# A change to a kernel

A Trainium2 kernel in raw Bass. Each change is traced through the code before it is run; then its result is given, and at the end why.

## The inputs

From the reference program:

~~~python
D_MODEL = 1024
BATCH = 1
SEQ = 256
DEPTH = 2
HEAD_DIM = 64
ATT_HEADS = (D_MODEL // 2) // HEAD_DIM
ATT_WIDTH = ATT_HEADS * HEAD_DIM
DILATED_BRANCHES = ((128, 1), (512, 4), (2048, 16))
ATT_BLOCK = 128
CONV_WIDTH = D_MODEL // 4
CONV_K = 3
GLA_HEADS = 4
GLA_VAL_WIDTH = D_MODEL // 4
GLA_KEY_WIDTH = GLA_VAL_WIDTH // 2
GLA_DV = GLA_VAL_WIDTH // GLA_HEADS
GLA_DK = GLA_KEY_WIDTH // GLA_HEADS
GLA_GATE_RANK = 16
GLA_GATE_TAU = 16.0
GLA_CHUNK = 32
MIX_WIDTH = ATT_WIDTH + CONV_WIDTH + GLA_VAL_WIDTH
IN_WIDTHS = (ATT_WIDTH, ATT_WIDTH, ATT_WIDTH,
             CONV_WIDTH, CONV_WIDTH, CONV_WIDTH,
             GLA_KEY_WIDTH, GLA_KEY_WIDTH,
             GLA_VAL_WIDTH, GLA_VAL_WIDTH,
             GLA_GATE_RANK)
IN_TOTAL = sum(IN_WIDTHS)
D_FF_DENSE = 2816
N_EXPERTS = 8
TOP_K = 2
D_FF_EXPERT = 3584
ROPE_THETA = 10000.0
EPS = 1e-6
NEG = -1e30
kernel_name = "hybrid_dilated_conv_gla_moe_trunk"
_drawn_inputs = setup_inputs
def setup_inputs(seed: int = 0) -> dict:
    key = jax.random.key(seed)
    ks = jax.random.split(key, 20)
    n_dense = (DEPTH + 1) // 2
    n_moe = DEPTH // 2
    nrm = jax.random.normal
    f32 = jnp.float32
    return {
        "x": nrm(ks[0], (BATCH, SEQ, D_MODEL), f32),
        "mix_norm": 1.0 + 0.02 * nrm(ks[1], (DEPTH, D_MODEL), f32),
        "w_in": nrm(ks[2], (DEPTH, D_MODEL, IN_TOTAL), f32) * D_MODEL ** -0.5,
        "w_gate_lr": nrm(ks[3], (DEPTH, GLA_GATE_RANK, GLA_KEY_WIDTH), f32) * GLA_GATE_RANK ** -0.5,
        "b_gate_lr": 0.1 * nrm(ks[4], (DEPTH, GLA_KEY_WIDTH), f32),
        "conv_w": nrm(ks[5], (DEPTH, CONV_K, CONV_WIDTH), f32) * CONV_K ** -0.5,
        "gla_norm": 1.0 + 0.02 * nrm(ks[6], (DEPTH, GLA_VAL_WIDTH), f32),
        "w_out": nrm(ks[7], (DEPTH, MIX_WIDTH, D_MODEL), f32) * MIX_WIDTH ** -0.5,
        "ffn_norm": 1.0 + 0.02 * nrm(ks[8], (DEPTH, D_MODEL), f32),
        "dense_w_gate": nrm(ks[9], (n_dense, D_MODEL, D_FF_DENSE), f32) * D_MODEL ** -0.5,
        "dense_w_up": nrm(ks[10], (n_dense, D_MODEL, D_FF_DENSE), f32) * D_MODEL ** -0.5,
        "dense_w_down": nrm(ks[11], (n_dense, D_FF_DENSE, D_MODEL), f32) * D_FF_DENSE ** -0.5,
        "router": nrm(ks[12], (n_moe, D_MODEL, N_EXPERTS), f32) * D_MODEL ** -0.5,
        "exp_w_gate": nrm(ks[13], (n_moe, N_EXPERTS, D_MODEL, D_FF_EXPERT), f32) * D_MODEL ** -0.5,
        "exp_w_up": nrm(ks[14], (n_moe, N_EXPERTS, D_MODEL, D_FF_EXPERT), f32) * D_MODEL ** -0.5,
        "exp_w_down": nrm(ks[15], (n_moe, N_EXPERTS, D_FF_EXPERT, D_MODEL), f32) * D_FF_EXPERT ** -0.5,
        "final_norm": 1.0 + 0.02 * nrm(ks[16], (D_MODEL,), f32),
    }
def setup_inputs(seed=0):
    import zlib
    import numpy as np
    out = dict(_drawn_inputs(seed))
    spreads = {}
    factors = {'gla_norm': 3.219, 'final_norm': 2.866}
    for name, (base, spread) in spreads.items():
        noise = np.random.default_rng([zlib.crc32(name.encode()), seed]).standard_normal(out[name].shape)
        drawn = base * np.exp(spread * noise) if base else spread * noise
        out[name] = __import__('jax').numpy.asarray(drawn.astype(out[name].dtype))
    for name, factor in factors.items():
        out[name] = (out[name] * factor).astype(out[name].dtype)
    return out
~~~

## The kernel

This version passes the check below. Parts that the changes do not touch are left out, as marked.

~~~python
from contextlib import ExitStack
import numpy as np
import concourse.bass as bass
from concourse import mybir
F32 = mybir.dt.float32
F32R = mybir.dt.float32r
I32 = mybir.dt.int32
U32 = mybir.dt.uint32
U8 = mybir.dt.uint8
ALU = mybir.AluOpType
ACT = mybir.ActivationFunctionType
AX_X = mybir.AxisListType.X
P = 128
D = 1024
SEQ = 256
TT = SEQ // P
KT = D // P
DEPTH = 2
EPS = 1e-6
# ... lines 20 to 29 left out
F_DENSE = 2816
N_EXP = 8
F_EXP = 3584
FB = 256
UNIT = 2048
RAW = 6
SPLIT = 3
MIX_UNITS = 16
DENSE_BLOCKS = F_DENSE // FB
EXP_BLOCKS = F_EXP // FB
DENSE_UNITS = 3 * DENSE_BLOCKS
EXP_UNITS = 3 * EXP_BLOCKS
BASE_MIX = (0, MIX_UNITS + DENSE_UNITS)
BASE_DENSE = MIX_UNITS
BASE_MOE = 2 * MIX_UNITS + DENSE_UNITS
LAST = EXP_BLOCKS - 1
EXP_LAPS = EXP_UNITS // RAW
# ... lines 47 to 52 stand in the diff
C_ROPE = C_LNC + 3 * P
C_E8 = C_ROPE + 2 * TT * HD
C_ALL = C_E8 + 8
# ... lines 56 to 66 left out
    for window, step in BRANCHES:
# ... lines 68 to 79 left out
    for n, half in enumerate(LEVELS[1:]):
# ... lines 81 to 85 left out
def build(nc, x, stream, w_z, w_gate, conv_w, gla_gain, gains, router, consts, masks, out):
    with ExitStack() as ctx:
        def sb(name, shape, dt=F32):
            return ctx.enter_context(nc.sbuf_tensor(name, shape, dt))
        def sem(name):
            return ctx.enter_context(nc.semaphore(name))
        ps = ctx.enter_context(nc.psum_tensor("ps", [P, 8, 512], F32))
        raw = sb("raw", [P, RAW, UNIT])
        w_hi = sb("w_hi", [P, SPLIT, UNIT], F32R)
        w_lo = sb("w_lo", [P, SPLIT, UNIT], F32R)
        h = sb("h", [P, TT, D])
        xT_hi = sb("xT_hi", [P, KT, SEQ], F32R)
# ... lines 98 to 108 left out
        cst = sb("cst", [P, C_ALL])
        msk = sb("msk", [P, len(LEVELS), P], U8)
        gain = sb("gain", [P, D])
        gate_x = sb("gate_x", [P, 2, FB])
        act_x = sb("act_x", [P, 2, FB])
        aT_hi = sb("aT_hi", [P, 2, 2, P], F32R)
        aT_lo = sb("aT_lo", [P, 2, 2, P], F32R)
        wz = sb("wz", [P, KT, RANK])
        wz_hi = sb("wz_hi", [P, KT, RANK], F32R)
        wz_lo = sb("wz_lo", [P, KT, RANK], F32R)
        wg = sb("wg", [RANK + 1, P])
# ... lines 120 to 126 stand in the diff
        den = sb("den", [P, TT, HEADS])
        rden = sb("rden", [P, TT, HEADS])
# ... lines 129 to 136 left out
        w_slot = sb("w_slot", [P, 1])
# ... lines 138 to 147 left out
        hn = big[:, 0:2048].rearrange("p (t d) -> p t d", t=TT)
# ... lines 149 to 162 left out
        def over_big(name, shape, at):
            return nc.alloc_sbuf_tensor_at(name, shape, F32R, offset=big_at + 4 * at)
# ... lines 165 to 170 stand in the diff
        z_log = work[:, 256:512].rearrange("p (t f) -> p t f", t=TT)
        log_a = work[:, 512:768].rearrange("p (t f) -> p t f", t=TT)
        probs = (small[:, 0:3 * P], small[:, 3 * P:6 * P], gain[:, 0:3 * P])
# ... lines 174 to 188 left out
        tw = small[:, 116:124].rearrange("p (t e) -> p t e", t=TT)
        flag = small[:, 124:132]
# ... lines 191 to 197 stand in the diff
        sq_act, hn_done, hnT_ps, hnT_hi, hnT_lo = (sem(n) for n in ("sq_act", "hn_done", "hnT_ps", "hnT_hi", "hnT_lo"))
        gain_used, first_tile, res_done = sem("gain_used"), sem("first_tile"), sem("res_done")
        wz_h, wz_l, zT_ps, zT_cp, zl_ps = (sem(n) for n in ("wz_h", "wz_l", "zT_ps", "zT_cp", "zl_ps"))
        zlog_done, loga_done, b_ps, b_cp = (sem(n) for n in ("zlog_done", "loga_done", "b_ps", "b_cp"))
        rope_mul, rope_add, qT_ps, kT_ps, qT_cp, kT_cp = (sem(n) for n in ("rope_mul", "rope_add", "qT_ps", "kT_ps", "qT_cp", "kT_cp"))
        v_cp, f_cp, t_cp = sem("v_cp"), sem("f_cp"), sem("t_cp")
# ... lines 204 to 209 left out
        class FfnSems:
            def __init__(self, name):
# ... lines 212 to 214 left out
                self.aT_ps = sem(f"{name}_aT_ps")
                self.aT_hi = sem(f"{name}_aT_hi")
                self.aT_lo = sem(f"{name}_aT_lo")
        fd, fm = FfnSems("dense"), FfnSems("moe")
        rt_h, rt_l, lgT_ps, lgT_cp, lg_ps, lg_exp_in, lg_exp, chosen_done, pos_ps, route_done, tok_h, tok_l = (
            sem(n) for n in ("rt_h", "rt_l", "lgT_ps", "lgT_cp", "lg_ps", "lg_exp_in", "lg_exp", "chosen_done", "pos_ps", "route_done", "tok_h", "tok_l"))
# ... lines 221 to 226 stand in the diff
                sp.wait_ge(lo_done, d * RAW + (n - RAW + 1))
            row = d * RAW + n if row is None else row
            src = stream[row] if isinstance(row, int) else stream[bass.ds(row, 1)].rearrange("a p c -> (a p) c")
            sp.dma_start(raw[:, n % RAW, :], src).then_inc(landed[n % RAW], 16)
        def hi_unit(act, n, d=0):
            act.wait_ge(landed[n % RAW], (d + (n // RAW + 1)) * 16)
            if n >= SPLIT:
                act.wait_ge(unit_used, d * RAW + (n - SPLIT + 1))
            nc.scalar.activation(w_hi[:, n % SPLIT, :], raw[:, n % RAW, :], ACT.Copy).then_inc(hi_done, 1)
        def lo_unit(dve, n, d=0):
            dve.wait_ge(hi_done, d * RAW + (n + 1))
            nc.vector.tensor_tensor(w_lo[:, n % SPLIT, :], raw[:, n % RAW, :], w_hi[:, n % SPLIT, :].bitcast(F32),
                                    ALU.subtract).then_inc(lo_done, 1)
        PASSES = ((0, 0), (1, 0), (0, 1))
        ALL_EXP = N_EXP * EXP_UNITS // RAW
        def w(n, part, a, b):
            return (w_hi, w_lo)[part][:, n % SPLIT, a:b]
        def used(eng, n, d=0):
            eng.wait_ge(unit_used, d * RAW + n)
# ... lines 246 to 255 stand in the diff
            with sp.Fori(0, DENSE_UNITS // RAW) as i:
                for j in range(RAW):
# ... lines 258 to 271 left out
            with sp.If(n_over > 0):
                with sp.Fori(0, n_over) as k:
# ... lines 274 to 277 left out
                    with sp.Fori(0, EXP_BLOCKS // 2 - 1) as i:
                        for j, at in enumerate((3, 4, 2, 6, 7, 5)):
                            load_unit(sp, BASE_MOE + 2 + j, d + i, row=e * EXP_UNITS + i * RAW + (BASE_MOE + at))
# ... lines 281 to 289 stand in the diff
            def link(ins):
                chain[0] += 1
                ins.then_inc(pool_chain, 1)
                pool.wait_ge(pool_chain, chain[0])
            pool.dma_start(wz[:, :, :], w_z[0]).then_inc(in_wz, 16)
            pool.dma_start(wg[:, :], w_gate[0]).then_inc(in_wz, 16)
# ... lines 296 to 330 left out
        def _(act):
            chain = [0]
            def link(ins):
                chain[0] += 1
                ins.then_inc(act_chain, 1)
# ... lines 336 to 370 stand in the diff
                    act.wait_ge(pool_chain, 1)
                copy(zT[0:RANK, :], ps[0:RANK, 7, 0:SEQ]).then_inc(zT_cp, 1)
# ... lines 373 to 444 left out
                for f in range(2):
                    copy(mixT_hi[:, 6 + f, :], ps[:, 5 + f, 0:SEQ], gg[:, L, f:f + 1]).then_inc(oT_hi, 1)
            def ffn_block(S, tiles, B, par, n, d=0):
                for t in range(tiles):
                    s = t if tiles == 2 else par
                    if t < tiles - 1:
                        act.wait_ge(S.gu_first, B + 1)
# ... lines 452 to 461 stand in the diff
                act.wait_ge(ga_ps, e + 1)
                copy(gath[:, 0, :], ps[:, 2, :]).then_inc(ga_act, 1)
# ... lines 464 to 468 left out
            def expert_out(e, n, d):
                used(act, n, d)
                act.wait_ge(slot_cp, 3 * (e + 1))
                copy(ys_hi[:, :], ps[:, 0:2, :].rearrange("p a d -> p (a d)"), w_slot[:, 0:1]).then_inc(y_hi, 1)
            def expert(e, q, d, before, follow):
                n = BASE_MOE
                for b in range(EXP_BLOCKS):
                    B, m = e * EXP_BLOCKS + b, n + 4 + 3 * b
                    more = follow or b < LAST
                    if b == 0 and before:
                        expert_out(e - 1, n + 2, d)
                    hi_unit(act, m if more else m - 2, d)
                    ffn_aT(fm, 1, B, b % 2)
                    if follow or b < LAST - 1:
                        hi_unit(act, m + 1, d)
                    if more:
                        ffn_block(fm, 1, B + 1, 1 - b % 2, m, d)
                    if follow or b < LAST - 1:
                        hi_unit(act, m + 2, d)
                    if b == 7 and follow:
                        gathered(e + 1)
                    if b == 9 and follow:
                        gather_hi(e + 1, 1 - q)
# ... lines 492 to 502 left out
            with act.Fori(0, (DENSE_BLOCKS - 1) // 2) as i:
                for p in range(2):
                    B = i * 2 + p
                    m = n0 + 4 + 3 * p
                    hi_unit(act, m, i)
                    ffn_aT(fd, 2, B, p)
# ... lines 509 to 522 stand in the diff
            gathered(0)
            gather_hi(0, 0)
            first_block_out(0, BASE_MOE, 0)
            expert(0, 0, 0, False, True)
            with act.Fori(0, N_EXP // 2 - 1) as i:
# ... lines 528 to 537 stand in the diff
                    d = k * EXP_LAPS + ALL_EXP
                    hi_unit(act, BASE_MOE, d)
                    hi_unit(act, BASE_MOE + 1, d)
                    gathered(e)
                    gather_hi(e, 0)
# ... lines 543 to 549 stand in the diff
            def link(ins):
                chain[0] += 1
                ins.then_inc(dve_chain, 1)
                dve.wait_ge(dve_chain, chain[0])
            def rsqrt_mean(src, n, width, y):
                t = nwt[:, 0:n]
                link(nc.vector.tensor_scalar(src, src, 1.0 / width, EPS, ALU.mult, ALU.add))
                link(nc.vector.tensor_scalar(y.bitcast(I32), src.bitcast(I32), -0.5, RSQRT_BITS, ALU.mult, ALU.add))
                for _ in range(3):
# ... lines 559 to 611 stand in the diff
                t2 = rope_t2[:, :, :].rearrange("p t (h d) -> p t h d", h=HEADS)
# ... lines 613 to 617 left out
                nc.vector.tensor_tensor(t2[:, :, :, half:HD], x[:, :, :, 0:half], s[:, :, :, half:HD],
                                        ALU.mult).then_inc(rope_mul, 1)
            def mixer(L):
# ... lines 621 to 634 stand in the diff
                rope_mults(0)
# ... lines 636 to 748 left out
                for f in range(2):
                    dve.wait_ge(oT_hi, 2 * L + f + 1)
                    nc.vector.scalar_tensor_tensor(out=mixT_lo[:, 6 + f, :], in0=ps[:, 5 + f, 0:SEQ],
                                                   scalar=gg[:, L, f:f + 1], in1=mixT_hi[:, 6 + f, :].bitcast(F32),
                                                   op0=ALU.mult, op1=ALU.subtract).then_inc(oT_lo, 1)
            def ffn_block(S, tiles, B, par, n, d=0):
                for t in range(tiles):
# ... lines 756 to 765 stand in the diff
                    src = ps[:, 6 + par, 0:FB].rearrange("p (f q) -> p f q", f=2)
                nc.vector.tensor_tensor(dst, src, hi.bitcast(F32), ALU.subtract).then_inc(S.aT_lo, 1)
            def dispatch(e, over):
                for t in range(TT):
                    s = slot[:, t, e:e + 1] if isinstance(e, int) else slot[:, t, bass.ds(e, 1)]
                    ins = nc.vector.tensor_scalar(disp[:, t, :], iota, 128.0 if over else 0.0, s, ALU.add, ALU.is_equal)
# ... lines 772 to 787 left out
            def expert_out(e):
                dve.wait_ge(y_hi, e + 1)
                nc.vector.scalar_tensor_tensor(out=ys_lo[:, :], in0=ps[:, 0:2, :].rearrange("p a d -> p (a d)"),
                                               scalar=w_slot[:, 0:1], in1=ys_hi[:, :].bitcast(F32), op0=ALU.mult,
                                               op1=ALU.subtract).then_inc(y_lo, 1)
            def scatter_add(e, t):
                dve.wait_ge(sc_ps, e * 2 + (t + 1))
                for half in range(2):
                    ins = nc.vector.tensor_tensor(h[:, t, half * 512:(half + 1) * 512], h[:, t, half * 512:(half + 1) * 512],
                                                  ps[:, 2 + half, :], ALU.add)
                ins.then_inc(sc_add, 1)
# ... lines 799 to 834 left out
            with dve.Fori(0, (DENSE_BLOCKS - 1) // 2) as i:
                for p in range(2):
                    B = i * 2 + p
                    m = n0 + 4 + 3 * p
                    lo_unit(dve, m, i)
                    ffn_aT(fd, 2, B, p)
# ... lines 841 to 848 stand in the diff
            nc.vector.tensor_tensor(rt_lo[:, :, :], rt[:, :, :], rt_hi[:, :, :].bitcast(F32), ALU.subtract).then_inc(rt_l, 1)
            norm(3, BASE_MOE, BASE_MOE + 1)
            dve.wait_ge(tok_h, 1)
            nc.vector.tensor_tensor(tok_lo[:, :, :], hn[:, :, :], tok_hi[:, :, :].bitcast(F32), ALU.subtract).then_inc(tok_l, 1)
            dve.wait_ge(lgT_ps, 1)
            nc.vector.tensor_copy(lgT, ps[0:N_EXP, 7, 0:SEQ]).then_inc(lgT_cp, 1)
# ... lines 855 to 858 left out
            for t in range(TT):
                ins = nc.vector.max_index(ix8[:, t, :], mx8[:, t, :], lg[:, t, :])
# ... lines 861 to 897 left out
            expert(0, 0, 0, False, True)
            with dve.Fori(0, N_EXP // 2 - 1) as i:
# ... lines 900 to 913 stand in the diff
                    d = k * EXP_LAPS + ALL_EXP
# ... lines 915 to 921 left out
                    expert(e, 0, d, False, False)
                    expert_out(e)
# ... lines 924 to 959 stand in the diff
                    for xp, wp in PASSES:
                        last = nc.tensor.matmul(dst, (hi, lo)[wp][:, k, :], (xT_hi, xT_lo)[xp][:, k, :],
# ... lines 962 to 1064 left out
            def mixer(L):
# ... lines 1066 to 1117 left out
                def run(count):
                    for _ in range(count):
                        next(pieces)
# ... lines 1121 to 1148 left out
                pe.wait_ge(o_done, L + 1)
                for f in range(2):
# ... lines 1151 to 1156 stand in the diff
                    if slots_of is not None:
                        pe.wait_ge(ga_lo, slots_of * 2 + (half + 1))
# ... lines 1159 to 1174 left out
            def act_T(S, tiles, B, par):
                pe.wait_ge(S.mul, (B + 1) * tiles)
                for t in range(tiles):
                    s = t if tiles == 2 else par
                    for f in range(2):
# ... lines 1180 to 1208 stand in the diff
                    pe.wait_ge(slot_cp, e * 3)
                for half in range(2):
# ... lines 1211 to 1231 left out
            def scatter(e, t):
                if t == 0:
                    pe.wait_ge(y_hi, e + 1)
                    pe.wait_ge(y_lo, e + 1)
                else:
                    pe.wait_ge(sc_add, e * 2 + 1)
                for half in range(2):
                    for part, src in enumerate((ys_hi, ys_lo)):
# ... lines 1240 to 1246 stand in the diff
                        gu = gate_up(fm, 1, B + 1, 1 - p, m, d, wait_mul=b > 0 or before, q=q)
                    elif follow:
                        gu = gate_up(fm, 1, B + 1, 1 - p, m, d, slots_of=e + 1, q=1 - q)
                    else:
                        gu = iter(())
# ... lines 1252 to 1263 left out
                    if b == 9 and follow:
                        gather_T(e + 1)
# ... lines 1266 to 1290 stand in the diff
            narrow(ps[0:N_EXP, 7, 0:SEQ], rt_hi, rt_lo).then_inc(lgT_ps, 1)
            pe.wait_ge(lgT_cp, 1)
# ... lines 1293 to 1304 left out
            with pe.Fori(0, N_EXP // 2 - 1) as i:
                for q in range(2):
# ... lines 1307 to 1317 stand in the diff
                    ex = pe.value_load(over_i[0:1, bass.ds(k + 1, 1)], min_val=0, max_val=N_EXP - 1)
                    d = k * EXP_LAPS + ALL_EXP
                    pe.wait_ge(sc_add, e * 2)
                    alone(e, d)
                    pe.wait_ge(y_hi, e)
# ... lines 1323 to 1335 left out
        gu = np.stack([g.reshape(D, nb, FB), u.reshape(D, nb, FB)], 2).reshape(D, nb * 2 * FB)
        gu = by_unit(gu, 2 * FB).reshape(nb, 2, P, UNIT)
# ... lines 1338 to 1344 left out
        gu = np.stack([g.reshape(D, nb, FB), u.reshape(D, nb, FB)], 2).reshape(D, nb * 2 * FB)
        gu = by_unit(gu, 2 * FB).reshape(nb, 2, P, UNIT)
# ... lines 1347 to 1349 left out
    for L in range(DEPTH):
# ... lines 1351 to 1357 left out
    consts, masks = shape_constants()
# ... lines 1359 to 1379 left out
~~~

## The check

Each version is built for the chip and then run in the instruction-level simulator with its race detector on. The run must end, and the outputs must be finite and agree with the reference within bounds. A version can fail by a data race, a semaphore race, a deadlock, NaN or inf, wrong values, a read of memory that it has not written, or a refusal by the build. The simulator fills memory that was never written with NaN and refuses most reads of bytes that still belong to an earlier tile. The race detector takes semaphore waits and drains, with what follows from them, as order. Queue order serves between TensorE's matmuls and transposes, except in the row-tile case below; on another engine it does not order a compute instruction's write after an earlier compute instruction's read, whatever the distance. It also counts as data races, when nothing orders them, two engines on one PSUM bank and 32-partition quadrant, reads included; two matmuls from different row tiles of one tiling mode into one bank and quadrant; and two Pool instructions in which different Q7 cores both read or both write the same 16 partitions, the cores being counted from each operand's start partition. A wait on an engine's compute instruction covers its earlier compute instructions. Most reads of SBUF or PSUM bytes last written under another tensor's name are refused, padding included.

## Change 1, to the kernel above

~~~diff
--- before.py
+++ after.py
@@ -47,6 +47,7 @@
 ALL_UNITS = BASE_MOE + N_EXP * EXP_UNITS
 assert DENSE_BLOCKS % 2 == 1 and EXP_BLOCKS % 2 == 0 and EXP_UNITS % RAW == 0
 RSQRT_BITS = float(0x5F3759DF)
+RS_K = -(0.5 ** (1.0 / 3.0))
 LEVELS = (128, 64, 32, 16, 8, 4, 2, 1)
 C_ID, C_TRI, C_ONES, C_STRI, C_IOTA = 0, 128, 256, 384, 512
 C_LNC = 640
@@ -120,7 +121,7 @@
         zT = sb("zT", [RANK + 1, SEQ])
         cw = sb("cw", [P, DEPTH, 2, 3])
         gg = sb("gg", [P, DEPTH, 2])
-        ss = sb("ss", [P, TT])
+        ss = sb("ss", [P, TT, 2])
         rs = sb("rs", [P, 8])
         nwt = sb("nwt", [P, 8])
         nmx = sb("nmx", [P, TT, HEADS])
@@ -165,6 +166,8 @@
         ys_hi = over_big("ys_hi", [P, D], 2 * D)
         ys_lo = over_big("ys_lo", [P, D], 3 * D)
         slotT = over_big("slotT", [P, SEQ], 4 * D)
+        end_aT_hi = over_big("end_aT_hi", [P, 2, 2, P], 7 * D)
+        end_aT_lo = over_big("end_aT_lo", [P, 2, 2, P], 7 * D + 512)
         qe = work[:, D:2 * D].rearrange("p (l t) -> p l t", l=8)
         o_sb = work[:, 0:D].rearrange("p (t n) -> p t n", t=TT)
         z_abs = work[:, 0:256].rearrange("p (t f) -> p t f", t=TT)
@@ -191,7 +194,9 @@
         cum = small[:, 132:140]
         sel = small[:, 140:148]
         lgT = small[0:N_EXP, 256:512]
-        in_x, in_gain0, in_cst, in_mask, in_small, in_gain, in_wz = (sem(n) for n in ("in_x", "in_gain0", "in_cst", "in_mask", "in_small", "in_gain", "in_wz"))
+        in_x0, in_x1, in_gain0, in_ident, in_cst, in_mask, in_small, in_gain, in_wz = (
+            sem(n) for n in ("in_x0", "in_x1", "in_gain0", "in_ident", "in_cst", "in_mask", "in_small", "in_gain", "in_wz"))
+        first_in, first_hi, first_lo = sem("first_in"), sem("first_hi"), sem("first_lo")
         landed = [sem(f"landed{i}") for i in range(RAW)]
         hi_done, lo_done, unit_used = sem("hi_done"), sem("lo_done"), sem("unit_used")
         dve_chain, act_chain, pool_chain = sem("dve_chain"), sem("act_chain"), sem("pool_chain")
@@ -221,6 +226,7 @@
         disp_done, ga_ps, ga_act, ga_dve, gaT_ps, ga_hi, ga_lo, slot_ps, slot_cp, y_hi, y_lo = (
             sem(n) for n in ("disp_done", "ga_ps", "ga_act", "ga_dve", "gaT_ps", "ga_hi", "ga_lo", "slot_ps", "slot_cp", "y_hi", "y_lo"))
         sc_ps, sc_add = sem("sc_ps"), sem("sc_add")
+        end_half, end_hi, end_lo, end_ps, over_done = (sem(n) for n in ("end_half", "end_hi", "end_lo", "end_ps", "over_done"))
         fin_done, out_sem = sem("fin_done"), sem("out_sem")
         def load_unit(sp, n, d=0, row=None):
             if n >= RAW:
@@ -246,10 +252,15 @@
         block = ctx.enter_context(nc.Block())
         @block.sync
         def _(sp):
-            sp.dma_start(h[:, :, :], x.rearrange("a (t p) d -> p (a t) d", p=P)).then_inc(in_x, 16)
+            sp.dma_start(h[:, 0, :], x[0, 0:P, :]).then_inc(in_x0, 16)
+            sp.dma_start(cst[:, 0:P], consts[:, 0:P]).then_inc(in_ident, 16)
             sp.dma_start(gain[:, :], gains[0:1, :].to_broadcast([P, D])).then_inc(in_gain0, 16)
-            sp.dma_start(cst[:, :], consts).then_inc(in_cst, 16)
-            for n in range(RAW):
+            sp.dma_start(raw[:, 0, 0:UNIT // 2], stream[0, :, 0:UNIT // 2]).then_inc(first_in, 16)
+            sp.dma_start(raw[:, 0, UNIT // 2:UNIT], stream[0, :, UNIT // 2:UNIT]).then_inc(landed[0], 16)
+            sp.dma_start(h[:, 1, :], x[0, P:2 * P, :]).then_inc(in_x1, 16)
+            load_unit(sp, 1)
+            sp.dma_start(cst[:, P:C_ALL], consts[:, P:C_ALL]).then_inc(in_cst, 16)
+            for n in range(2, RAW):
                 load_unit(sp, n)
             for n in range(RAW, MIX_UNITS):
                 load_unit(sp, n)
@@ -281,9 +292,11 @@
                     for j, at in enumerate((-3, -2, -4, -1)):
                         load_unit(sp, BASE_MOE + EXP_UNITS - 4 + j, d, row=e * EXP_UNITS + (BASE_MOE + EXP_UNITS + at))
             for t in range(TT):
-                sp.wait_ge(fin_done, t + 1)
-                sp.dma_start(out[0, t * P:(t + 1) * P, :], hn[:, t, :]).then_inc(out_sem, 16)
-            sp.wait_ge(out_sem, 16 * TT)
+                for half in range(2):
+                    c = slice(half * 512, (half + 1) * 512)
+                    sp.wait_ge(fin_done, 2 * t + half + 1)
+                    sp.dma_start(out[0, t * P:(t + 1) * P, c], hn[:, t, c]).then_inc(out_sem, 16)
+            sp.wait_ge(out_sem, 64)
         @block.gpsimd
         def _(pool):
             chain = [0]
@@ -336,35 +349,45 @@
                 act.wait_ge(act_chain, chain[0])
             def copy(dst, src, scale=1.0):
                 return nc.scalar.activation(dst, src, ACT.Copy, scale=scale)
-            def norm(i, next_unit=None):
-                for t in range(TT):
-                    if i == 0:
-                        act.wait_ge(in_x, 16)
-                    elif i < 4:
-                        act.wait_ge(res_done, 2 * (i - 1) + t + 1)
-                    else:
-                        act.wait_ge(res_done, 2 * (i - 1) + 1)
-                    nc.scalar.activation(hn[:, t, :], h[:, t, :], ACT.Square, accum_out=ss[:, t:t + 1]).then_inc(sq_act, 1)
-                    if t == 0 and next_unit is not None:
-                        hi_unit(act, next_unit)
-                if i < 4:
-                    for c in range(4):
-                        if c == 2 and i == 0:
-                            hi_unit(act, 0)
-                            hi_unit(act, 1)
-                        t, half = c // 2, c % 2
-                        act.wait_ge(hnT_ps, 4 * i + c + 1)
-                        copy(xT_hi[:, 4 * half:4 * half + 4, t * P:(t + 1) * P],
-                             ps[:, c, :].rearrange("p (k q) -> p k q", k=4)).then_inc(hnT_hi, 1)
+            def squares(i, t):
+                for half in range(2):
+                    c = slice(half * 512, (half + 1) * 512)
+                    if i:
+                        act.wait_ge(res_done, 4 * (i - 1) + 2 * t + half + 1)
+                    ins = nc.scalar.activation(hn[:, t, c], h[:, t, c], ACT.Square, scale=D ** -0.5, accum_out=ss[:, t, half:half + 1])
+                ins.then_inc(sq_act, 1)
+            def normed_hi(i, t):
+                for half in range(2):
+                    act.wait_ge(hnT_ps, 4 * i + 2 * t + half + 1)
+                    copy(xT_hi[:, 4 * half:4 * half + 4, t * P:(t + 1) * P],
+                         ps[:, 2 * t + half, :].rearrange("p (k q) -> p k q", k=4)).then_inc(hnT_hi, 1)
+            def norm(i, next_unit):
+                squares(i, 0)
+                hi_unit(act, next_unit)
+                normed_hi(i, 0)
+                squares(i, 1)
+                normed_hi(i, 1)
+            def norm_first():
+                act.wait_ge(in_x0, 16)
+                squares(0, 0)
+                act.wait_ge(first_in, 16)
+                copy(w_hi[:, 0, 0:UNIT // 2], raw[:, 0, 0:UNIT // 2]).then_inc(first_hi, 1)
+                normed_hi(0, 0)
+                act.wait_ge(landed[0], 16)
+                copy(w_hi[:, 0, UNIT // 2:UNIT], raw[:, 0, UNIT // 2:UNIT]).then_inc(hi_done, 1)
+                act.wait_ge(in_x1, 16)
+                squares(0, 1)
+                hi_unit(act, 1)
+                normed_hi(0, 1)
             def mixer(L):
                 n0 = BASE_MIX[L]
                 split = lambda j: hi_unit(act, n0 + j)
                 if L == 0:
-                    norm(0)
+                    norm_first()
                 act.wait_ge(in_wz, 32 * (L + 1))
                 copy(wz_hi[:, :, :], wz[:, :, :]).then_inc(wz_h, 1)
                 if L == 1:
-                    norm(2)
+                    norm(2, n0 + 1)
                 split(2)
                 act.wait_ge(zT_ps, L + 1)
                 if L == 0:
@@ -452,10 +475,10 @@
                     else:
                         used(act, n, d)
                     nc.scalar.activation(gate_x[:, s, :], ps[:, 4 + s, 0:FB], ACT.Silu).then_inc(S.silu, 1)
-            def ffn_aT(S, tiles, B, par):
+            def ffn_aT(S, tiles, B, par, to_hi=aT_hi):
                 act.wait_ge(S.aT_ps, B + 1)
                 if tiles == 2:
-                    copy(aT_hi[:, :, :, :], ps[:, 6 + par, :].rearrange("p (t f q) -> p t f q", t=2, f=2)).then_inc(S.aT_hi, 1)
+                    copy(to_hi[:, :, :, :], ps[:, 6 + par, :].rearrange("p (t f q) -> p t f q", t=2, f=2)).then_inc(S.aT_hi, 1)
                 else:
                     copy(aT_hi[:, par, :, :], ps[:, 6 + par, 0:FB].rearrange("p (f q) -> p f q", f=2)).then_inc(S.aT_hi, 1)
             def gathered(e):
@@ -509,14 +532,13 @@
                     hi_unit(act, m + 1, i)
                     ffn_block(fd, 2, B + 1, 0, m, i)
                     hi_unit(act, m + 2, i)
-            ffn_aT(fd, 2, DENSE_BLOCKS - 1, 0)
-            hi_unit(act, BASE_MIX[1] + 1)
+            ffn_aT(fd, 2, DENSE_BLOCKS - 1, 0, end_aT_hi)
             mixer(1)
             act.wait_ge(in_small, 48)
             copy(rt_hi[:, :, :], rt[:, :, :]).then_inc(rt_h, 1)
             hi_unit(act, BASE_MOE)
             norm(3, BASE_MOE + 1)
-            act.wait_ge(hn_done, 8)
+            act.wait_ge(hn_done, 16)
             copy(tok_hi[:, :, :], hn[:, :, :]).then_inc(tok_h, 1)
             act.wait_ge(lg_exp_in, 1)
             nc.scalar.activation(tw[:, :, 1:2], tw[:, :, 0:1], ACT.Exp).then_inc(lg_exp, 1)
@@ -528,10 +550,16 @@
                 for q in range(2):
                     expert(i * 2 + (1 + q), 1 - q, i * (2 * EXP_LAPS) + (1 + q) * EXP_LAPS, True, True)
             last = N_EXP - 1
-            expert(last, 1, last * EXP_LAPS, True, False)
-            expert_out(last, ALL_UNITS, 0)
             act.wait_ge(route_done, 1)
             n_over = act.value_load(over_i[0:1, 0:1], min_val=0, max_val=3)
+            expert(last, 1, last * EXP_LAPS, True, False)
+            act.wait_ge(end_half, 1)
+            act.wait_ge(slot_cp, 3 * N_EXP)
+            copy(ys_hi[:, 0:512], ps[:, 0, :], w_slot[:, 0:1]).then_inc(end_hi, 1)
+            used(act, ALL_UNITS)
+            copy(ys_hi[:, 512:D], ps[:, 1, :], w_slot[:, 0:1]).then_inc(y_hi, 1)
+            squares(4, 0)
+            squares(4, 1)
             with act.If(n_over > 0):
                 with act.Fori(0, n_over) as k:
                     e = k + N_EXP
@@ -543,7 +571,9 @@
                     first_block_out(e, BASE_MOE, d)
                     expert(e, 0, d, False, False)
                     expert_out(e, BASE_MOE + EXP_UNITS, d)
-            norm(4)
+                act.wait_ge(over_done, 1)
+                squares(4, 0)
+                squares(4, 1)
         @block.vector
         def _(dve):
             chain = [0]
@@ -559,53 +589,77 @@
                     link(nc.vector.scalar_tensor_tensor(out=t, in0=y, scalar=-0.5, in1=y, op0=ALU.mult, op1=ALU.mult))
                     link(nc.vector.tensor_tensor(t, t, src, ALU.mult))
                     link(nc.vector.scalar_tensor_tensor(out=y, in0=t, scalar=1.5, in1=y, op0=ALU.add, op1=ALU.mult))
-            def norm(i, end=None, next_unit=None):
-                def residual(t):
-                    if t == 0:
-                        dve.wait_ge(first_tile, i)
-                    else:
-                        used(dve, end)
-                    for half in range(2):
-                        ins = nc.vector.tensor_tensor(h[:, t, half * 512:(half + 1) * 512], h[:, t, half * 512:(half + 1) * 512],
-                                                      ps[:, 2 * t + half, :], ALU.add)
-                    ins.then_inc(res_done, 1)
-                def scale(t):
-                    dve.wait_ge(sq_act, 2 * i + t + 1)
-                    rsqrt_mean(ss[:, t:t + 1], 1, D, rs[:, t:t + 1])
-                    if i == 0:
-                        dve.wait_ge(in_gain0, 16)
-                    else:
-                        dve.wait_ge(in_gain, 16 * i)
-                    ins = nc.vector.scalar_tensor_tensor(out=hn[:, t, :], in0=h[:, t, :], scalar=rs[:, t:t + 1],
-                                                         in1=gain[:, :], op0=ALU.mult, op1=ALU.mult)
-                    ins.then_inc(fin_done if i == 4 else hn_done, 1)
-                def lo(c):
-                    t, half = c // 2, c % 2
-                    dve.wait_ge(hnT_hi, 4 * i + c + 1)
+            def rms(i, t):
+                dve.wait_ge(sq_act, 2 * i + t + 1)
+                m, y, q = ss[:, t, 0:1], rs[:, t:t + 1], nwt[:, 0:1]
+                link(nc.vector.tensor_scalar(m, m, ss[:, t, 1:2], EPS, ALU.add, ALU.add))
+                link(nc.vector.tensor_scalar(y.bitcast(I32), m.bitcast(I32), -0.5, RSQRT_BITS, ALU.mult, ALU.add))
+                link(nc.vector.scalar_tensor_tensor(out=q, in0=y, scalar=m, in1=y, op0=ALU.mult, op1=ALU.mult))
+                r = nwt[:, 1:2]
+                link(nc.vector.tensor_scalar(r, q, 0.375 * RS_K, -1.25 * RS_K, ALU.mult, ALU.add))
+                link(nc.vector.tensor_scalar(r, r, q, 1.875 * RS_K, ALU.mult, ALU.add))
+                link(nc.vector.tensor_tensor(y, y, r, ALU.mult))
+                link(nc.vector.scalar_tensor_tensor(out=q, in0=y, scalar=m, in1=y, op0=ALU.mult, op1=ALU.mult))
+                link(nc.vector.scalar_tensor_tensor(out=y, in0=q, scalar=-3.0 * RS_K * RS_K, in1=y, op0=ALU.add, op1=ALU.mult))
+            def residual(i, t, end):
+                if t == 0:
+                    dve.wait_ge(first_tile, i)
+                else:
+                    used(dve, end)
+                for half in range(2):
+                    c = slice(half * 512, (half + 1) * 512)
+                    nc.vector.tensor_tensor(h[:, t, c], h[:, t, c], ps[:, 2 * t + half, :], ALU.add).then_inc(res_done, 1)
+            def scale(i, t):
+                if i == 0:
+                    dve.wait_ge(in_gain0, 16)
+                else:
+                    dve.wait_ge(in_gain, 16 * i)
+                for half in range(2):
+                    c = slice(half * 512, (half + 1) * 512)
+                    nc.vector.scalar_tensor_tensor(out=hn[:, t, c], in0=h[:, t, c], scalar=rs[:, t:t + 1], in1=gain[:, c],
+                                                   op0=ALU.mult, op1=ALU.mult).then_inc(fin_done if i == 4 else hn_done, 1)
+            def normed_lo(i, t):
+                for half in range(2):
+                    dve.wait_ge(hnT_hi, 4 * i + 2 * t + half + 1)
                     hi = xT_hi[:, 4 * half:4 * half + 4, t * P:(t + 1) * P].bitcast(F32)
                     nc.vector.tensor_tensor(xT_lo[:, 4 * half:4 * half + 4, t * P:(t + 1) * P],
-                                            ps[:, c, :].rearrange("p (k q) -> p k q", k=4), hi, ALU.subtract).then_inc(hnT_lo, 1)
-                if end is not None:
-                    residual(0)
-                scale(0)
-                if end is not None:
-                    residual(1)
-                    lo(0)
-                    lo(1)
-                scale(1)
-                if i == 4:
-                    return
-                dve.wait_ge(hn_done, 2 * (i + 1))
+                                            ps[:, 2 * t + half, :].rearrange("p (k q) -> p k q", k=4), hi,
+                                            ALU.subtract).then_inc(hnT_lo, 1)
+            def gain_free(i):
+                dve.wait_ge(hn_done, 4 * (i + 1))
                 dve.sem_inc(gain_used, 1)
-                if end is None:
-                    lo(0)
-                    lo(1)
-                    lo_unit(dve, 0)
-                    lo_unit(dve, 1)
-                if next_unit is not None:
+            def norm(i, end, next_unit):
+                residual(i, 0, end)
+                rms(i, 0)
+                scale(i, 0)
+                if i < 3:
                     lo_unit(dve, next_unit)
-                lo(2)
-                lo(3)
+                    normed_lo(i, 0)
+                    residual(i, 1, end)
+                else:
+                    residual(i, 1, end)
+                    normed_lo(i, 0)
+                rms(i, 1)
+                scale(i, 1)
+                gain_free(i)
+                normed_lo(i, 1)
+                if i == 3:
+                    lo_unit(dve, next_unit)
+            def norm_first():
+                rms(0, 0)
+                scale(0, 0)
+                dve.wait_ge(first_hi, 1)
+                nc.vector.tensor_tensor(w_lo[:, 0, 0:UNIT // 2], raw[:, 0, 0:UNIT // 2], w_hi[:, 0, 0:UNIT // 2].bitcast(F32),
+                                        ALU.subtract).then_inc(first_lo, 1)
+                normed_lo(0, 0)
+                dve.wait_ge(hi_done, 1)
+                nc.vector.tensor_tensor(w_lo[:, 0, UNIT // 2:UNIT], raw[:, 0, UNIT // 2:UNIT],
+                                        w_hi[:, 0, UNIT // 2:UNIT].bitcast(F32), ALU.subtract).then_inc(lo_done, 1)
+                rms(0, 1)
+                scale(0, 1)
+                gain_free(0)
+                lo_unit(dve, 1)
+                normed_lo(0, 1)
             def rope_mults(first):
                 x = ps[:, first:first + 2, :].rearrange("p t (h d) -> p t h d", h=HEADS)
                 t1 = rope_t1[:, :, :].rearrange("p t (h d) -> p t h d", h=HEADS)
@@ -621,14 +675,14 @@
                 n0 = BASE_MIX[L]
                 split = lambda j: lo_unit(dve, n0 + j)
                 if L == 0:
-                    norm(0)
+                    norm_first()
                 dve.wait_ge(wz_h, L + 1)
                 nc.vector.tensor_tensor(wz_lo[:, :, :], wz[:, :, :], wz_hi[:, :, :].bitcast(F32), ALU.subtract).then_inc(wz_l, 1)
                 if L == 0:
                     dve.wait_ge(in_cst, 16)
                     dve.wait_ge(in_small, 48)
                 else:
-                    norm(2, BASE_MIX[1])
+                    norm(2, n0, n0 + 1)
                 split(2)
                 split(3)
                 used(dve, n0 + 2)
@@ -756,10 +810,10 @@
                     s = t if tiles == 2 else par
                     dve.wait_ge(S.silu, B * tiles + (t + 1))
                     nc.vector.tensor_tensor(act_x[:, s, :], gate_x[:, s, :], ps[:, 4 + s, FB:2 * FB], ALU.mult).then_inc(S.mul, 1)
-            def ffn_aT(S, tiles, B, par):
+            def ffn_aT(S, tiles, B, par, to_lo=aT_lo, to_hi=aT_hi):
                 dve.wait_ge(S.aT_hi, B + 1)
                 if tiles == 2:
-                    dst, hi = aT_lo[:, :, :, :], aT_hi[:, :, :, :]
+                    dst, hi = to_lo[:, :, :, :], to_hi[:, :, :, :]
                     src = ps[:, 6 + par, :].rearrange("p (t f q) -> p t f q", t=2, f=2)
                 else:
                     dst, hi = aT_lo[:, par, :, :], aT_hi[:, par, :, :]
@@ -841,8 +895,7 @@
                     lo_unit(dve, m + 1, i)
                     ffn_block(fd, 2, B + 1, 0, m, i)
                     lo_unit(dve, m + 2, i)
-            ffn_aT(fd, 2, DENSE_BLOCKS - 1, 0)
-            lo_unit(dve, BASE_MIX[1] + 1)
+            ffn_aT(fd, 2, DENSE_BLOCKS - 1, 0, end_aT_lo, end_aT_hi)
             mixer(1)
             lo_unit(dve, BASE_MOE)
             dve.wait_ge(rt_h, 1)
@@ -900,14 +953,29 @@
                 for q in range(2):
                     expert(i * 2 + (1 + q), 1 - q, i * (2 * EXP_LAPS) + (1 + q) * EXP_LAPS, True, True)
             last = N_EXP - 1
-            expert(last, 1, last * EXP_LAPS, True, False)
-            expert_out(last)
-            for t in range(TT):
-                scatter_add(last, t)
-            dve.wait_ge(sc_add, 2 * N_EXP)
             dve.wait_ge(route_done, 1)
             n_over = dve.value_load(over_i[0:1, 0:1], min_val=0, max_val=3)
+            expert(last, 1, last * EXP_LAPS, True, False)
+            for half in range(2):
+                c = slice(half * 512, (half + 1) * 512)
+                if half == 0:
+                    dve.wait_ge(end_hi, 1)
+                else:
+                    dve.wait_ge(y_hi, N_EXP)
+                nc.vector.scalar_tensor_tensor(out=ys_lo[:, c], in0=ps[:, half, :], scalar=w_slot[:, 0:1],
+                                               in1=ys_hi[:, c].bitcast(F32), op0=ALU.mult,
+                                               op1=ALU.subtract).then_inc(y_lo if half else end_lo, 1)
+            for t in range(TT):
+                for half in range(2):
+                    c = slice(half * 512, (half + 1) * 512)
+                    if half == 0:
+                        dve.wait_ge(end_ps, t + 1)
+                    else:
+                        dve.wait_ge(sc_ps, 2 * N_EXP - 1 + t)
+                    nc.vector.tensor_tensor(h[:, t, c], h[:, t, c], ps[:, 2 + 2 * t + half, :], ALU.add).then_inc(res_done, 1)
             with dve.If(n_over > 0):
+                dve.wait_ge(res_done, 16)
+                dve.sem_inc(sc_add, 2)
                 with dve.Fori(0, n_over) as k:
                     e = k + N_EXP
                     ex = dve.value_load(over_i[0:1, bass.ds(k + 1, 1)], min_val=0, max_val=N_EXP - 1)
@@ -924,36 +992,43 @@
                     for t in range(TT):
                         scatter_add(e, t)
                     dve.wait_ge(sc_add, e * 2 + 2)
-            dve.sem_inc(res_done, 1)
-            norm(4)
+                dve.sem_inc(over_done, 1)
+                dve.wait_ge(sq_act, 12)
+            for t in range(TT):
+                rms(4, t)
+                scale(4, t)
         @block.tensor
         def _(pe):
             def unit_ready(n, d=0):
                 pe.wait_ge(lo_done, d * RAW + (n + 1))
             def norm(i, t):
-                pe.wait_ge(hn_done, 2 * i + t + 1)
-                for half in range(2):
+                for half in range(2):
+                    pe.wait_ge(hn_done, 4 * i + 2 * t + half + 1)
                     for kk in range(4):
                         k = 4 * half + kk
                         last = nc.tensor.transpose(ps[:, 2 * t + half, kk * P:(kk + 1) * P], hn[:, t, k * P:(k + 1) * P], ident)
                     last.then_inc(hnT_ps, 1)
             def first_block(i, n, bank, first_done=None):
-                norm(i, 0)
                 for t in range(TT):
                     for half in range(2):
                         pe.wait_ge(hnT_lo, 4 * i + 2 * t + half + 1)
-                        unit_ready(n + half)
+                        if i == 0 and t == half == 0:
+                            pe.wait_ge(first_lo, 1)
+                        else:
+                            unit_ready(n + half)
                         for kk in range(4):
                             k = 4 * half + kk
+                            if i == 0 and t == half == 0 and kk == 2:
+                                unit_ready(n)
+                            if t == 0 and half == 1 and kk == 2:
+                                norm(i, 1)
                             for xp, wp in PASSES:
                                 last = nc.tensor.matmul(ps[:, bank + t, :], (xT_hi, xT_lo)[xp][:, k, t * P:(t + 1) * P],
                                                         w(n + half, wp, kk * 512, (kk + 1) * 512),
                                                         start=(k == 0 and xp == wp), stop=(k == KT - 1 and wp == 1))
                         if t == 1:
                             last.then_inc(unit_used, 1)
-                        elif half == 0:
-                            norm(i, 1)
-                        elif first_done is not None:
+                        elif half == 1 and first_done is not None:
                             last.then_inc(first_done, 1)
             def narrow(dst, hi, lo):
                 for k in range(KT):
@@ -1151,6 +1226,8 @@
                     for t in range(TT):
                         last = nc.tensor.transpose(ps[:, 5 + f, t * P:(t + 1) * P], cc[:, t, f * P:(f + 1) * P], ident)
                 last.then_inc(oT_ps, 1)
+                run(13)
+                norm(2 * L + 1, 0)
                 whole(pieces)
             def gate_up(S, tiles, B, par, n, d, wait_mul=True, slots_of=None, q=0):
                 for half in range(2):
@@ -1180,29 +1257,63 @@
                         c = t * FB + f * P
                         last = nc.tensor.transpose(ps[:, 6 + par, c:c + P], act_x[:, s, f * P:(f + 1) * P], ident)
                 last.then_inc(S.aT_ps, 1)
+            def down_tile(n, t, a_hi, a_lo, first, final, inner=(0, 1)):
+                for half in range(2):
+                    for f in inner:
+                        for xp, wp in PASSES:
+                            last = nc.tensor.matmul(ps[:, 2 * t + half, :], (a_hi, a_lo)[xp][:, f, :],
+                                                    w(n, wp, f * D + half * 512, f * D + (half + 1) * 512),
+                                                    start=(first and f == 0 and xp == wp),
+                                                    stop=(final and f == 1 and wp == 1), skip_group_check=True)
+                return last
             def down(S, tiles, B, par, n, d, first, final):
                 unit_ready(n, d)
                 pe.wait_ge(S.aT_lo, B + 1)
-                by_tile = final and tiles == 2
-                for t, f in [(t, f) for t in range(tiles) for f in range(2)] if by_tile else \
-                        [(t, f) for f in range(2) for t in range(tiles)]:
+                for t in range(tiles):
                     s = t if tiles == 2 else par
-                    for half in range(2):
+                    last = down_tile(n, t, aT_hi[:, s], aT_lo[:, s], first, final)
+                last.then_inc(unit_used, 1)
+            def dense_end(n):
+                unit_ready(n - 1)
+                pe.wait_ge(fd.aT_lo, DENSE_BLOCKS - 1)
+                down_tile(n - 1, 0, aT_hi[:, 0], aT_lo[:, 0], False, False)
+                act_T(fd, 2, DENSE_BLOCKS - 1, 0)
+                down_tile(n - 1, 1, aT_hi[:, 1], aT_lo[:, 1], False, False, (0,))
+                unit_ready(n)
+                pe.wait_ge(fd.aT_lo, DENSE_BLOCKS)
+                down_tile(n, 0, end_aT_hi[:, 0], end_aT_lo[:, 0], False, True).then_inc(first_tile, 1)
+                down_tile(n - 1, 1, aT_hi[:, 1], aT_lo[:, 1], False, False, (1,)).then_inc(unit_used, 1)
+                down_tile(n, 1, end_aT_hi[:, 1], end_aT_lo[:, 1], False, True, (0,))
+                norm(2, 0)
+                down_tile(n, 1, end_aT_hi[:, 1], end_aT_lo[:, 1], False, True, (1,)).then_inc(unit_used, 1)
+            def expert_end(e, n):
+                unit_ready(n)
+                pe.wait_ge(fm.aT_lo, e * EXP_BLOCKS + EXP_BLOCKS)
+                for half in range(2):
+                    for f in range(2):
                         for xp, wp in PASSES:
-                            last = nc.tensor.matmul(ps[:, 2 * t + half, :], (aT_hi, aT_lo)[xp][:, s, f, :],
+                            last = nc.tensor.matmul(ps[:, half, :], (aT_hi, aT_lo)[xp][:, LAST % 2, f, :],
                                                     w(n, wp, f * D + half * 512, f * D + (half + 1) * 512),
-                                                    start=(first and f == 0 and xp == wp),
-                                                    stop=(final and f == 1 and wp == 1), skip_group_check=True)
-                    if by_tile and (t, f) == (0, 1):
-                        last.then_inc(first_tile, 1)
-                last.then_inc(unit_used, 1)
-            def step(S, tiles, B, p, n, d, first, final=False, wait_mul=True):
-                gu = gate_up(S, tiles, B + 1, 1 - p, n, d, wait_mul)
+                                                    start=False, stop=(f == 1 and wp == 1), skip_group_check=True)
+                    last.then_inc(unit_used if half else end_half, 1)
+                for half in range(2):
+                    if half == 0:
+                        pe.wait_ge(end_lo, 1)
+                    else:
+                        pe.wait_ge(y_lo, N_EXP)
+                    for t in range(TT):
+                        for part, src in enumerate((ys_hi, ys_lo)):
+                            last = nc.tensor.matmul(ps[:, 2 + 2 * t + half, :], slotT[:, t * P:(t + 1) * P],
+                                                    src[:, half * 512:(half + 1) * 512], start=(part == 0), stop=(part == 1))
+                        last.then_inc(sc_ps if half else end_ps, 1)
+            def step(S, tiles, B, p, n, d, first, then_down=True):
+                gu = gate_up(S, tiles, B + 1, 1 - p, n, d)
                 next(gu)
                 act_T(S, tiles, B, p)
                 for _ in gu:
                     pass
-                down(S, tiles, B, p, n + 2, d, first, final)
+                if then_down:
+                    down(S, tiles, B, p, n + 2, d, first, False)
             def gather(e):
                 pe.wait_ge(disp_done, e + 1)
                 if not isinstance(e, int) or e > 0:
@@ -1240,7 +1351,7 @@
                         last = nc.tensor.matmul(ps[:, 2 + half, :], slotT[:, t * P:(t + 1) * P],
                                                 src[:, half * 512:(half + 1) * 512], start=(part == 0), stop=(part == 1))
                 last.then_inc(sc_ps, 1)
-            def expert(e, col, q, d, before, follow):
+            def expert(e, col, q, d, before, follow, ends=False):
                 for b in range(EXP_BLOCKS):
                     B, p, m = e * EXP_BLOCKS + b, b % 2, BASE_MOE + 2 + 3 * b
                     if b < LAST:
@@ -1266,25 +1377,28 @@
                     if b == 0 and before:
                         pe.wait_ge(y_hi, e)
                         pe.wait_ge(y_lo, e)
-                    down(fm, 1, B, p, m + 2 if follow or b < LAST else m, d, b == 0, b == LAST)
+                    if follow or b < LAST or not ends:
+                        down(fm, 1, B, p, m + 2 if follow or b < LAST else m, d, b == 0, b == LAST)
             def alone(e, d):
                 gather(e)
                 gather_T(e)
                 for _ in gate_up(fm, 1, e * EXP_BLOCKS, 0, BASE_MOE, d, wait_mul=False, slots_of=e):
                     pass
-            pe.wait_ge(in_cst, 16)
+            pe.wait_ge(in_ident, 16)
+            norm(0, 0)
             mixer(0)
             n0 = BASE_DENSE
             first_block(1, n0, 4, fd.gu_first)
             step(fd, 2, 0, 0, n0 + 2, 0, True)
             step(fd, 2, 1, 1, n0 + 5, 0, False)
-            with pe.Fori(1, (DENSE_BLOCKS - 1) // 2) as i:
+            with pe.Fori(1, (DENSE_BLOCKS - 1) // 2 - 1) as i:
                 for p in range(2):
                     step(fd, 2, i * 2 + p, p, n0 + 2 + 3 * p, i, False)
-            act_T(fd, 2, DENSE_BLOCKS - 1, 0)
-            down(fd, 2, DENSE_BLOCKS - 1, 0, n0 + DENSE_UNITS - 1, 0, False, True)
+            laps = (DENSE_BLOCKS - 1) // 2 - 1
+            step(fd, 2, DENSE_BLOCKS - 3, 0, n0 + 2, laps, False)
+            step(fd, 2, DENSE_BLOCKS - 2, 1, n0 + 5, laps, False, False)
+            dense_end(n0 + DENSE_UNITS - 1)
             mixer(1)
-            norm(3, 0)
             norm(3, 1)
             pe.wait_ge(hnT_lo, 16)
             pe.wait_ge(rt_l, 1)
@@ -1307,11 +1421,10 @@
                     e = i * 2 + (1 + q)
                     expert(e, e, 1 - q, i * (2 * EXP_LAPS) + (1 + q) * EXP_LAPS, True, True)
             last_e = N_EXP - 1
-            expert(last_e, last_e, 1, last_e * EXP_LAPS, True, False)
-            scatter(last_e, 0)
-            scatter(last_e, 1)
             pe.wait_ge(route_done, 1)
             n_over = pe.value_load(over_i[0:1, 0:1], min_val=0, max_val=3)
+            expert(last_e, last_e, 1, last_e * EXP_LAPS, True, False, True)
+            expert_end(last_e, ALL_UNITS - 1)
             with pe.If(n_over > 0):
                 with pe.Fori(0, n_over) as k:
                     e = k + N_EXP
~~~

### Trace

1. The hunks, in order.
- A constant `RS_K`. `ss` grows to `[P, TT, 2]`. `end_aT_hi` and `end_aT_lo` are laid over big at words 7D to 8D. New semaphores for split inputs and for the end.
- SP: x, the constants and unit 0 arrive in parts; the output leaves in four halves.
- ACT: half-tile `squares`, new `norm` and `norm_first`, `to_hi` in `ffn_aT`, `hn_done` 16, a split end, and `value_load` moved up.
- DVE: `rms`, `residual`, `scale`, `normed_lo`, a new last residual on banks 2 to 5, and the overflow branch.
- PE: norm(i,0) leaves `first_block`; `run(13)` and a norm go into the mixer; `dense_end`, `expert_end` and a shorter dense loop.

2. Does `rms` compute 1/sqrt? Square with scale D**-0.5 sums x²/D per half, and `m = ss0 + ss1 + EPS`. With q = y²m, r = K(0.375q² - 1.25q + 1.875), so y becomes K·y1. The second q is K²q1, and `(q - 3K²)·y` = K³(q1 - 3)y1. K³ = -0.5 makes it 0.5(3 - q1)y1, a Newton step. A 3.4% start gives about 1e-4 after the cubic step, then about 1e-8. Every step is inside `link`, so the shared `nwt` columns are ordered.

3. Start. `first_in` covers raw columns 0:1024 and `landed[0]` the rest. ACT: `first_hi`, then `hi_done` 1. DVE: `first_lo`, then `lo_done` 1. Unit 6 is loaded over raw slot 0 after `lo_done` 1, which follows both DVE halves and, through `hi_done`, both ACT halves. `landed[0]` is 16, then 32 for unit 6, as `hi_unit` asks. PE reads kk 0,1 (columns 0:1024) after `first_lo`, and at kk 2 takes `unit_ready(n)`. Is there a cycle at t=0, half=1? It waits `lo_done` 2, from `lo_unit(dve, 1)` after `gain_free(0)`. That needs `hn_done` 4 and ACT's `hi_unit(act, 1)`, which follows `squares(0, 1)`; neither needs PE's norm(0,1). PE then runs norm(0,1), and `normed_lo(0, 1)` follows. No cycle.

4. Constants. PE now waits only `in_ident`, yet reads other columns later. DVE waits `in_cst` after `wz_lo`, before its further mixer work. PE's cumulative-sum operands come from DVE's `loga_done`, which would carry that wait; the reading lines are left out. A small doubt stays.

5. Counts. `res_done`: residuals of i=1,2,3 give 4 each (12), the end gives 4 (16). `squares(4, t)` waits 13, 14, 15, 16. `sq_act`: 8 after i=3, then 9 and 10; `rms(4,t)` waits 9 and 10. `hn_done`: 4 per norm, 16 after i=3, matching ACT's wait before `tok_hi`. `fin_done` goes 1 to 4, `out_sem` 64. `first_tile` waits 1, 2, 3.

6. Dense loop. BASE_DENSE is 16 and there are 11 blocks. `Fori(1, 4)` covers B=2..7. B=8 has n=18+24=42; B=9 has n=21+24=45, gate-up units 45,46 and its down unit 47 postponed. `dense_end(48)` handles 47 and 48.
B=9's activations stay in `aT_hi`, while B=10 goes to `end_aT_hi`. So ACT's copy after `act_T` does not overwrite what PE still reads for tile 1. Tile 0 gets f=0,1 of 47 then of 48, and `first_tile` rises to 2. Tile 1 gets 47 f=0, 47 f=1, then 48. `unit_used` goes 47, 48, 49.
Can norm(2,0) deadlock? `hn_done` 9 needs `residual(2, 0)`, `squares(2, 0)` and `scale`, with no unit wait in between. `hi_unit(50)` needs `unit_used` 48, raised before norm(2,0). Unit 49 was split in the last loop trip with `unit_used` 47 available. DVE's `residual(2, 1)` waits 49, raised after PE's norm(2,0), which does not wait for it. No cycle.
Banks: transposes write 0,1 only after DVE's residual read them, and tile 1 uses 2,3.

7. Mixer end. `run(13)` then norm(1,0) or norm(3,0). PE waits `hn_done` 4i+1, which needs `first_tile` and, for i=3, `hi_unit(BASE_MOE)` with `unit_used` 63 beforehand. Whether 13 more pieces reach tile 0's last matmul is decided by the left-out generator. A count that covers three units and tile 0 of the fourth is plausible. This cannot be closed. The later `hi_unit(66)` needs 64, but stands after `squares(3, 0)`, so it does not block norm(3,0). DVE's `lo_unit(next)` comes after `scale`. For i=3 `residual(3, 1)` waits 65, met by `whole(pieces)`.

8. Does squares or the new overlay hit live bytes? hn[:,1] is written only after `residual(i, 1)` has waited for all units, so PE's pieces are finished. The end_aT words 7D to 8D are written by ACT and DVE under their own names before PE reads them. Mixer(1)'s compute writers follow `residual(2, 1)`, which waits for PE's last read. Whether big holds something persistent there, or ends earlier, is in left-out lines.

9. The expert end. ALL_UNITS is 65+336=401; n=400, slot 1. The replaced down had 106+294=400. Half 0 (bank 0) raises `end_half`; half 1 (bank 1) raises `unit_used` to 401. ACT reads bank 0 while PE writes bank 1: different banks, which the Trainium skill's PSUM page permits. DVE reads bank 0 after `end_hi`, bank 1 after `y_hi` 8, so it never meets ACT there. `y_lo` reaches 8.
Scatter writes banks 2, 4, then 3, 5. Banks 4 and 5 were last read by silu and mul, before `aT_lo`, which PE waited on. Banks 2 and 3 were last read for the scatter of expert 6 and then the slot tables of expert 7, all before `end_lo`: ACT waited `slot_cp` 24, and DVE's scatter_add precedes. `end_ps` goes 1, 2; `sc_ps` goes 15, 16; DVE waits exactly these.
DVE's in-place h adds follow scatter_add(6), covered by the later `aT_lo`, PE, `end_ps` chain. `scale(4)` reads h after `sq_act`, which followed `res_done`.

10. Overflow, if taken: `sc_add` is 14 and `sem_inc(sc_add, 2)` makes 16, which PE waits. ACT squares again after `over_done`, giving `sq_act` 12, which DVE waits. With 128 places and about 64 tokens per expert, this branch is unlikely. `over_i` is read after `route_done`, only earlier than before.

11. Operands. `ss[:, t, 1:2]` and `m` are [P,1] SBUF scalars on VectorE, legal, and all start at partition 0. DMAs name SBUF and DRAM only.

12. Weighing. No printed line gives a fault. The riskiest new access is PE's norm(2,0) into banks 0,1 in the middle of the tail; it is closed by `pe.wait_ge(hn_done, 4 * i + 2 * t + half + 1)`. The main remainder is `run(13)`, which would deadlock if the count were short, followed by hidden uses of the big words 7D to 8D. A pass is forecast.

Verdict before the run: it passes the check (chance of passing: 80 in 100).

### Result

The version passed the check. It also gave the right result on a Trainium2 chip.

## Why change 1 passed

A near version failed with a data race:

~~~text
RaceCondition: Single-core race (core 0)
READ(w_hi) without proper synchronization with prior op WRITE(w_hi) which is Activation instruction #141, but this READ is only synchronized with Activation instructions through #140.
Prior Instruction I-761 : ACT Activation wait:S[unit_used]>=R[Activation_tmp_758] out=[dt.float32r@w_hi_set:[[6144, 128], [1, 2048]]] in=[dt.float32@raw_set:[[12288, 128], [1, 2048]], 0, 1, 0] func=ActivationFunctionType.Copy  update:S[hi_done]++1
[cut]
~~~

From that version to this one:

~~~diff
--- before.py
+++ after.py
@@ -1275,13 +1275,13 @@
                 last.then_inc(unit_used, 1)
             def dense_end(n):
-                unit_ready(n - 3)
+                unit_ready(n - 1)
                 pe.wait_ge(fd.aT_lo, DENSE_BLOCKS - 1)
-                down_tile(n - 3, 0, aT_hi[:, 0], aT_lo[:, 0], False, False)
+                down_tile(n - 1, 0, aT_hi[:, 0], aT_lo[:, 0], False, False)
                 act_T(fd, 2, DENSE_BLOCKS - 1, 0)
-                down_tile(n - 3, 1, aT_hi[:, 1], aT_lo[:, 1], False, False, (0,))
+                down_tile(n - 1, 1, aT_hi[:, 1], aT_lo[:, 1], False, False, (0,))
                 unit_ready(n)
                 pe.wait_ge(fd.aT_lo, DENSE_BLOCKS)
                 down_tile(n, 0, end_aT_hi[:, 0], end_aT_lo[:, 0], False, True).then_inc(first_tile, 1)
-                down_tile(n - 3, 1, aT_hi[:, 1], aT_lo[:, 1], False, False, (1,)).then_inc(unit_used, 1)
+                down_tile(n - 1, 1, aT_hi[:, 1], aT_lo[:, 1], False, False, (1,)).then_inc(unit_used, 1)
                 down_tile(n, 1, end_aT_hi[:, 1], end_aT_lo[:, 1], False, True, (0,))
                 norm(2, 0)
~~~

The place where this could most easily have broken is the postponed down projection in `dense_end(n0 + DENSE_UNITS - 1)`, with n = 48.

`step(fd, 2, DENSE_BLOCKS - 2, 1, n0 + 5, laps, False, False)` starts at unit 21 + 24 = 45. Units 45 and 46 are gate/up for block 10, so block 9's down weights are unit 47, which is `n - 1`, in slot 47 % 3 = 2. `unit_ready(n - 1)` waits `lo_done` 48, and through `hi_done` that covers both halves of the split. The next writer of slot 2 is unit 50, and `hi_unit` makes it wait for `unit_used` 48. PE raises that only on the last read of unit 47, `(1,)).then_inc(unit_used, 1)`. Unit 48 goes to slot 0, so the two units coexist.

The near version named `n - 3`, unit 45 in slot 0, and its unit wait asked only for `lo_done` 46. The `fd.aT_lo` wait of 10 reaches ACT's `ffn_aT` copy for block 9, which stands just before the copy of unit 48 in the ACT loop; this fits a read synchronized through #140 but not #141. Unit 45 was already counted used, so the ACT loop's copy of unit 48 into slot 0 needed only `unit_used` 46. The message shows such a copy: a register-held `unit_used` wait, slot 0 of both `w_hi` and `raw`. On the last trip it is likely unit 48; the message does not name the reading instruction. The deciding rule, that a wait must cover the write, comes from the message and the check's terms.

The trace in hindsight. Step 6 decided it: it derived 47 as the postponed unit, `unit_used` going 47, 48, 49, and the wait of 48 before unit 50. It did not state the slots, 2 against 0, which is what the near version got wrong, and step 12 named the transposes as the riskiest access instead. Steps 4, 7 and 8 rested on left-out lines; the pass settles that `run(13)` does not deadlock and that no race or foreign-tile read was reported for the constants or the overlaid words. The step count of the generator in step 7 remains a guess. Whether the overflow branch of step 10 was taken is not printed.

To carry over. When a ring-buffered consumer is postponed past its usual place, recompute its unit number and slot, then check that its ready wait covers that unit and that the slot's next writer waits for a count raised only after the postponed last read.
